# A change to a kernel

A Trainium2 kernel in raw Bass. Each change is traced through the code before it is run; then its result is given, and at the end why.

## The inputs

From the reference program:

~~~python
D_MODEL = 2048
BATCH = 1
SEQ = 256
DEPTH = 1
PLE_DIM = 256
MIX_WIDTH = D_MODEL
HG_KEY = 128
HG_VAL = 128
HG_WIDTH = MIX_WIDTH // 2
HG_HEADS = HG_WIDTH // HG_KEY
ATT_HEAD_DIM = 128
ATT_WIDTH = MIX_WIDTH - HG_WIDTH
ATT_HEADS = ATT_WIDTH // ATT_HEAD_DIM
DILATED_BRANCHES = ((128, 1), (512, 4), (2048, 16))
ATT_BLOCK = 128
CHUNK = 64
D_FF = 5632
CONV_WIDTH = 3
EPS = 1e-6
IN_SIZES = (HG_WIDTH, HG_WIDTH, HG_WIDTH, HG_WIDTH, ATT_WIDTH, ATT_WIDTH, ATT_WIDTH)
IN_COLS = sum(IN_SIZES)
MEM_LEN = 256
HEAD_DIM = 128
N_CONV_GROUPS = 4
CONV_W = N_CONV_GROUPS * HEAD_DIM
CONV_K = 31
N_FOX_HEADS = 8
FOX_W = N_FOX_HEADS * HEAD_DIM
N_MEM_HEADS = 4
MEM_W = N_MEM_HEADS * HEAD_DIM
MIX_W = CONV_W + FOX_W + MEM_W
Q_BLOCK = 128
FORGET_BIAS_INIT = 2.0
D_IN = 3 * CONV_W + 4 * FOX_W + N_FOX_HEADS + 2 * MEM_W
_drawn_inputs = setup_inputs
def setup_inputs(seed=0):
    out = dict(first_inputs(seed))
    for name, value in second_inputs(seed + 1).items():
        if name != "x":
            out[name + "_2"] = value
    return out
def setup_inputs(seed=0):
    import zlib
    import numpy as np
    out = dict(_drawn_inputs(seed))
    spreads = {}
    factors = {'conv_b': 3.489,
     'mem_2': 3.391,
     'norm_g_2': 4.972,
     'mem_norm_g_2': 8.0,
     'b_f_2': 64.0,
     'conv_b_2': 39.043,
     'conv_ln_g_2': 42.152,
     'conv_ln_b_2': 171.871,
     'w_mem_kv_2': 3.228}
    for name, (base, spread) in spreads.items():
        noise = np.random.default_rng([zlib.crc32(name.encode()), seed]).standard_normal(out[name].shape)
        drawn = base * np.exp(spread * noise) if base else spread * noise
        out[name] = __import__('jax').numpy.asarray(drawn.astype(out[name].dtype))
    for name, factor in factors.items():
        out[name] = (out[name] * factor).astype(out[name].dtype)
    return out
~~~

## The kernel

This version passes the check below. Parts that the changes do not touch are left out, as marked.

~~~python
from contextlib import ExitStack
import numpy as np
import concourse.bass as bass
from concourse import mybir
F32 = mybir.dt.float32
F32R = mybir.dt.float32r
BF16 = mybir.dt.bfloat16
U8 = mybir.dt.uint8
ALU = mybir.AluOpType
ACT = mybir.ActivationFunctionType
AX_X = mybir.AxisListType.X
P = 128
T = 256
D = 2048
KT = D // P
HEADS = 8
MEM_HEADS = 4
GROUPS = 4
TAPS = 31
FF = 5632
FT = FF // P
# ... lines 22 to 25 left out
SCALE = float(P) ** -0.5
# ... lines 27 to 32 left out
MASKED = -1e30
# ... lines 34 to 36 left out
G_UP, U_UP = 80, 80
G_DOWN, U_DOWN = 168, 168
G_PE = 232
G_AHEAD = 238
G_PG, U_PG = 234, 184
# ... lines 42 to 50 left out
TILES_OUT = KT - 4
# ... lines 52 to 78 left out
def build(nc, a, out):
    with ExitStack() as ctx:
        def sem(name):
            return ctx.enter_context(nc.semaphore(name))
# ... lines 83 to 104 left out
        ident = sb("ident", [P, P])
        ones = sb("ones", [P, P])
# ... lines 107 to 109 left out
        tmp = sb("tmp", [P, 2, T])
        rstd = sb("rstd", [P, T])
# ... lines 112 to 117 left out
        mult = sb("mult", [P, 3 * P], BF16)
        bias_att = sb("bias_att", [P, 3 * P], BF16)
# ... lines 120 to 124 left out
        act_a = sb("act_a", [P, KT, 2 * T], F32R)
# ... lines 126 to 132 left out
        xs_mix = big[:, 0:KT, :]
# ... lines 134 to 155 left out
        aqT = work1("aqT", [P, T])
        akT = work1("akT", [P, T])
# ... lines 158 to 235 left out
        ps = ctx.enter_context(nc.psum_tensor("ps", [P, 2, 2 * T], F32))
        ps_lev = ctx.enter_context(nc.psum_tensor("ps_lev", [P, 2, 2, T], F32))
        ps_sc = ctx.enter_context(nc.psum_tensor("ps_sc", [P, 2 * T], F32))
        ps_t = ctx.enter_context(nc.psum_tensor("ps_t", [P, 2 * T], F32))
        bank_a = ctx.enter_context(nc.psum_tensor("bank_a", [P, 2 * T], F32))
        ps_a, ps_cross = bank_a[:, 0:T], bank_a[:, T:T + P]
        bank_b = ctx.enter_context(nc.psum_tensor("bank_b", [P, 2 * T], F32))
        ps_b = bank_b[:, 0:T]
# ... lines 244 to 249 left out
        S = {}
        def s(name):
            if name not in S:
                S[name] = sem(name)
            return S[name]
# ... lines 255 to 280 left out
        def wait(eng, name, n):
            if not (isinstance(n, int) and n == 0):
                eng.wait_ge(s(name), n)
# ... lines 284 to 314 left out
        def _(sp):
# ... lines 316 to 327 left out
            def constant(dst, name, done="consts_in"):
                full = tuple(slice(None) for _ in dst.shape)
                sp.dma_start(dst[full], a[name]).then_inc(s(done), 16)
# ... lines 331 to 391 left out
        def _(act):
            chain = Chain(act, scalar_step)
            link = chain.link
            def ahead_hi():
                act.wait_ge(w_landed[G_AHEAD % NS], landings(0, NS, G_AHEAD, 0))
                act.wait_ge(w_used, G_AHEAD - NS + 1)
                act.activation(whi[:, G_AHEAD % NS, :], ahead[:, :], ACT.Copy).then_inc(w_hi, 1)
            def hi(start, i, per, j, cells=KT):
                slot = (start + j) % NS
                act.wait_ge(w_landed[slot], landings(i, per, start, j))
                act.activation(whi[:, slot, 0:cells * P], stage[:, slot, 0:cells * P], ACT.Copy).then_inc(w_hi, 1)
            def evac(u, b, ahead=0, bank=None):
                act.wait_ge(w_used, u + ahead + 1)
                act.wait_ge(out_free, u + 1)
                act.activation(small[:, b, :], (ps[:, b, :] if bank is None else bank)[:, T:2 * T], ACT.Copy).then_inc(small_ready, 1)
# ... lines 407 to 418 left out
            def split_hi(dst, src, done, scale=1.0):
                act.activation(dst, src, ACT.Copy, scale=scale).then_inc(step(done, 0)[0] if done in steps else s(done), 1)
# ... lines 421 to 424 left out
            act.activation(dummy[:, 1:2], dummy[:, 0:1], ACT.Copy).then_inc(small_ready, FIRST)
# ... lines 426 to 430 left out
            def quarter_hi(c):
                act.wait_ge(s("xg"), (c + 1) * KT // QUARTERS)
                act.activation(act_a[:, quarter(c), 0:T], xg[:, quarter(c), :], ACT.Copy).then_inc(s("xs_x_hi"), 1)
# ... lines 434 to 438 left out
            for k in range(WHOLE, KT, 2):
                await_chunk(act, k)
                act.activation(three_hi[:, k:k + 2, :, :], three[:, k:k + 2, :, :], ACT.Copy).then_inc(s("three_hi"), 1)
                for c in (k, k + 1):
                    act.activation(act_a[:, c, 0:T], h[:, c, :], ACT.Copy, scale=x_gain[:, c:c + 1]).then_inc(s("xs_x_hi"), 1)
            squared(2)
            act.wait_ge(w_landed[3], 16)
            act.activation(whi[:, 3, WHOLE * P:], stage[:, 3, WHOLE * P:], ACT.Copy).then_inc(s("three_hi"), 1)
            act.activation(whi[:, 3, 0:WHOLE * P], stage[:, 3, 0:WHOLE * P], ACT.Copy).then_inc(w_hi, FIRST + 1)
            squared(3)
            hi(G_MIX, 0, 8, 4)
            norm(rstd[:, :], "x", ps_a)
            act.preload_act_table_set("exp_and_others")
            def mem_hi(tiles):
                for k in tiles:
                    split_hi(xs_mem[:, k, 0:T], mem_raw[:, k, :], "xs_mem_hi", column("mem_norm_g_2", k))
            def attention_turned(n):
                wait(act, "p_turned", n + 1)
# ... lines 457 to 463 stand in the diff
            def tanh(e, x, lin, done, i, scale=1.0):
                wait(act, lin, i + 1)
                act.activation(e[:, :], x[:, :], ACT.Tanh, scale=scale).then_inc(s(done), 1)
            def turned(dst, ready, done, i):
                wait(act, ready, i + 1)
                act.activation(dst[:, :, :], ps_t[:, 0:T].rearrange("p (a b) -> p a b", a=2), ACT.Copy).then_inc(s(done), 1)
# ... lines 470 to 473 left out
            def cross(i):
                wait(act, "lev_ready", i * 5 + 5)
                act.activation(sT[:, P:2 * P], ps_cross, ACT.Copy).then_inc(s("cross_ready"), 1)
# ... lines 477 to 496 left out
            def second_head():
# ... lines 498 to 503 left out
                act.activation(ones_r[:, :], ones[:, :], ACT.Copy).then_inc(event("ones_rounded")[0], 1)
# ... lines 505 to 584 left out
            for j in range(4):
                act.wait_ge(w_used, U_OUT + j + 1)
                act.wait_ge(out_free, U_OUT + j + 1)
                act.activation(small[:, j % 2, :], out_banks[j][:, T:2 * T], ACT.Copy).then_inc(small_ready, 1)
# ... lines 589 to 612 left out
            def split_gated(pair):
                act.wait_ge(s("gv_done"), pair + 1)
                act.activation(big[:, bass.ds(pair, 1), 0:T], cy[:, 1:2, :], ACT.Copy).then_inc(s("xs_g_hi"), 1)
# ... lines 616 to 739 left out
            def fox_turned(n):
                wait(act, "fp_turned", n + 1)
                act.activation(fpT[:, 0:3 * P], ps_t[:, 0:3 * P], ACT.Copy).then_inc(s("fpT_ready"), 1)
            def fox_out(n):
                wait(act, "fo_done", n + 1)
                act.activation(xs_y[:, bass.ds(GROUPS + n, 1), 0:T], fo[:, :].unsqueeze(1), ACT.Copy).then_inc(s("fo_hi"), 1)
# ... lines 746 to 773 left out
            def fox_values_kept(gr):
# ... lines 775 to 777 left out
                for t in range(2):
                    act.activation(fvfour[:, t, :], wide_banks[t], ACT.Copy, scale=cols[:, 28 + t:29 + t]).then_inc(s("fvtok_ready"), 1)
# ... lines 780 to 805 left out
            def memory_turned(n):
                act.wait_ge(s("mp_turned"), n + 1)
                act.activation(fpT[:, :], ps_t[:, :], ACT.Copy).then_inc(s("mpT_ready"), 1)
            def memory_out(n):
                act.wait_ge(s("mo_done"), n + 1)
                act.activation(xs_y[:, GROUPS + HEADS + n, 0:T], fo[:, :], ACT.Copy).then_inc(s("mo_hi"), 1)
            for n in range(MEM_HEADS):
# ... lines 813 to 828 left out
                act.activation(fvtok[:, :, :], ps_b.rearrange("p (a b) -> p a b", a=2), ACT.Copy).then_inc(s("mvtok_ready"), 1)
            act.wait_ge(s("cl_ready"), GROUPS)
            act.activation(usq[:, :, :], uc[:, :, :], ACT.Tanh, scale=0.5).then_inc(event("cl_sig")[0], 1)
            for k in range(GROUPS):
# ... lines 833 to 836 left out
                if k == 0:
                    act.wait_ge(*event("cs_ready"))
                    act.activation(xs_cv[:, :, 0:T], uc[:, :, :], ACT.Copy).then_inc(s("xs_cv_hi"), 1)
# ... lines 840 to 854 left out
            act.activation(token_rest[:, :], bank_b[:, :], ACT.Copy).then_inc(event("rest_kept")[0], 1)
            def token_root_made(half, src):
# ... lines 857 to 865 left out
                act.activation(cols[:, 6 + half:7 + half], cols[:, 4 + half:5 + half], ACT.Exp, scale=-0.5).then_inc(event(f"root_{half}")[0], 1)
                act.wait_ge(*event(f"root_{half}"))
                act.wait_ge(*event(f"gained_{half}"))
                act.activation(o_out[:, half, TILES_OUT * P:], token_gained[:, half, :], ACT.Copy,
                               scale=cols[:, 6 + half:7 + half]).then_inc(event(f"out_{half}")[0], 1)
# ... lines 871 to 875 left out
            act.activation(token_rows[:, :], bank_b[:, 0:P], ACT.Copy).then_inc(event("rows_kept")[0], 1)
        @block.vector
        def _(dve):
            chain = Chain(dve, vector_step)
            link = chain.link
            def lo(start, i, per, j, cells=KT):
                dve.wait_ge(w_hi, i * per + (start + j + 1))
                slot = (start + j) % NS
                part = slice(0, cells * P)
                dve.tensor_tensor(wlo[:, slot, part], stage[:, slot, part], whi[:, slot, part].bitcast(F32),
                                  ALU.subtract).then_inc(w_lo, 1)
            def ahead_lo():
                dve.wait_ge(w_hi, G_AHEAD + 1)
                dve.tensor_tensor(wlo[:, G_AHEAD % NS, :], ahead[:, :], whi[:, G_AHEAD % NS, :].bitcast(F32),
                                  ALU.subtract).then_inc(w_lo, 1)
            def add(u, b, dst=None, bank=None):
                dve.wait_ge(small_ready, u + 1)
                dve.tensor_tensor(tmp[:, b, :] if dst is None else dst, (ps[:, b, :] if bank is None else bank)[:, 0:T], small[:, b, :],
                                  ALU.add).then_inc(out_free, 1)
            def scaled(u, b, dst, done, by=None, factor=None):
                dve.wait_ge(out_free, u + 3)
                by = rstd[:, :] if by is None else by
                if factor is None:
                    dve.tensor_tensor(dst, tmp[:, b, :], by, ALU.mult).then_inc(s(done), 1)
                else:
                    dve.scalar_tensor_tensor(out=dst, in0=tmp[:, b, :], scalar=factor, in1=by,
# ... lines 902 to 910 stand in the diff
            link(dve.memset(eps[:, :], EPS))
            dve.memset(dummy[:, :], 0.0).then_inc(out_free, FIRST)
            dve.memset(warm[:, :], 0.0).then_inc(out_free, 2)
# ... lines 914 to 920 left out
            def quarter_lo(c):
                dve.wait_ge(s("xg"), (c + 1) * KT // QUARTERS)
                dve.wait_ge(s("xs_x_hi"), c + 1)
                dve.tensor_tensor(act_a[:, quarter(c), T:2 * T], xg[:, quarter(c), :],
                                  act_a[:, quarter(c), 0:T].bitcast(F32), ALU.subtract).then_inc(s("xs_x"), 1)
# ... lines 926 to 936 left out
            for n, k in enumerate(range(WHOLE, KT, 2)):
                dve.wait_ge(s("three_hi"), n + 1)
                dve.tensor_tensor(three_lo[:, k:k + 2, :, :], three[:, k:k + 2, :, :], three_hi[:, k:k + 2, :, :].bitcast(F32),
                                  ALU.subtract).then_inc(s("three_lo"), 1)
                for c in (k, k + 1):
                    dve.wait_ge(s("xs_x_hi"), c - WHOLE + 3)
                    dve.scalar_tensor_tensor(out=act_a[:, c, T:2 * T], in0=h[:, c, :], scalar=x_gain[:, c:c + 1],
                                             in1=act_a[:, c, 0:T].bitcast(F32), op0=ALU.mult, op1=ALU.subtract).then_inc(s("xs_x"), 1)
            squares_joined(2)
            dve.wait_ge(s("three_hi"), WHOLE // 2 + 1)
            dve.tensor_tensor(wlo[:, 3, WHOLE * P:], stage[:, 3, WHOLE * P:], whi[:, 3, WHOLE * P:].bitcast(F32),
                              ALU.subtract).then_inc(s("three_lo"), 1)
            dve.wait_ge(w_hi, FIRST + 1)
            dve.tensor_tensor(wlo[:, 3, 0:WHOLE * P], stage[:, 3, 0:WHOLE * P], whi[:, 3, 0:WHOLE * P].bitcast(F32),
                              ALU.subtract).then_inc(w_lo, FIRST + 1)
# ... lines 952 to 956 left out
            middle, half, ex = cols[:, 16:24], cols[:, 24:32], cols[:, 8:16]
            link(dve.tensor_tensor(ex, column("lb", 0, HEADS), column("lb", 0, HEADS), ALU.subtract))
            link(dve.tensor_scalar(ex, ex, 1.0, None, ALU.add))
            link(dve.tensor_tensor(ex, ex, ex, ALU.subtract))
            link(dve.tensor_scalar(half, ex, -0.5, 0.5, ALU.mult, ALU.add))
            link(dve.tensor_tensor(middle, ex, half, ALU.add))
            dve.wait_ge(*event("x_norm"))
            dve.tensor_tensor(hfx[:, :], first_outputs[0], rstd[:, :], ALU.mult).then_inc(s("hf_lin"), 1)
            dve.scalar_tensor_tensor(out=hqx[:, :], in0=first_outputs[1], scalar=0.5, in1=rstd[:, :],
                                     op0=ALU.mult, op1=ALU.mult).then_inc(s("hq_lin"), 1)
            dve.tensor_tensor(iT[:, :], first_outputs[2], rstd[:, :], ALU.mult).then_inc(s("i_ready"), 1)
            def mem_lo(tiles):
                for k in tiles:
                    dve.wait_ge(*step("xs_mem_hi", k + 1))
                    dve.scalar_tensor_tensor(out=xs_mem[:, k, T:2 * T], in0=mem_raw[:, k, :],
                                             scalar=column("mem_norm_g_2", k), in1=xs_mem[:, k, 0:T].bitcast(F32),
                                             op0=ALU.mult, op1=ALU.subtract).then_inc(s("xs_mem"), 1)
            def recurrence_gain(n):
# ... lines 975 to 977 left out
                dve.tensor_tensor(osq_lo[:, :], osq[:, :], osq_hi[:, :].bitcast(F32), ALU.subtract).then_inc(s("osq_split"), 1)
            def recurrence_variance(n):
                wait(dve, "o_summed", n + 1)
                dve.tensor_scalar(var[:, :], ps_a, 1.0 / P, EPS, ALU.mult, ALU.add).then_inc(s("var_ready"), 1)
            def recurrence_gated(n):
# ... lines 983 to 991 stand in the diff
                dve.tensor_tensor(osb[:, 0:P], on1[:, 0:P], var[:, 0:P], ALU.mult).then_inc(s("o_done"), 1)
                dve.tensor_tensor(osb[:, T - 1:P - 1:-1], on1[:, P:T], var[:, P:T], ALU.mult).then_inc(s("o_done"), 1)
            def recurrence_split(n):
                wait(dve, "o_hi", n + 1)
                dve.tensor_tensor(xs_mix[:, bass.ds(n, 1), T:2 * T], osb[:, :].unsqueeze(1),
                                  xs_mix[:, bass.ds(n, 1), 0:T].bitcast(F32), ALU.subtract).then_inc(s("mix_done"), 1)
            diag = sT[:, :].rearrange("p (c t) -> p c t", c=3)[:, 0:3:2, :]
            def place_levels(i, levels):
                for n in levels:
                    if n % 2 == 0:
                        wait(dve, "lev_ready", i * 5 + n // 2 + 1)
                    wait(dve, "lev_used", i * LEVELS + n)
                    dve.memset(dummy[:, 0:1], 0.0)
                    made = ps_lev[:, n // 2 % 2, n % 2, :]
                    if n == 0:
                        dst, mask, made = diag, *(x.rearrange("p (c t) -> p c t", c=2) for x in (lmask[:, n, :], made))
                    else:
                        m = 2 ** (n - 1)
                        dst, mask = query_half(sT[:, :], m, 2 * P), query_half(lmask[:, n, :], m)
                        made = made[:, 0:P].rearrange("p (c b m) -> p c b m", c=2, m=m)
                    dve.copy_predicated(dst, mask, made).then_inc(s("lev_used"), 1)
            def decay_made(i, levels=5):
# ... lines 1014 to 1016 left out
                link(dve.tensor_scalar(pfx[:, :], ef[:, :], cols[:, bass.ds(24 + i, 1)], cols[:, bass.ds(16 + i, 1)],
# ... lines 1018 to 1023 left out
            def attention_max(i):
                wait(dve, "sc_ready", i + 1)
# ... lines 1026 to 1042 left out
            def first_head():
# ... lines 1044 to 1049 left out
                add(u + 3, 1)
                lo(G_MIX, 0, 8, 6)
                queries_scaled(u + 3, 1)
                dve.wait_ge(s("i_ready"), 1)
# ... lines 1054 to 1060 stand in the diff
                lo(G_MIX, 0, 8, 8)
                dve.wait_ge(s("ak_ready"), 1)
                add(u + 6, 0)
                scaled(u + 6, 0, hgx[:, :], "hg_lin", factor=0.5)
# ... lines 1065 to 1068 left out
            def second_head():
# ... lines 1070 to 1073 left out
                place_levels(0, range(4))
# ... lines 1075 to 1080 left out
                place_levels(0, range(4, LEVELS))
# ... lines 1082 to 1111 left out
            def mixers_head(i, before, memory=True, behind=0):
# ... lines 1113 to 1125 left out
                add(u + 3, 1 - behind)
                lo(start, i, 8, 6)
                queries_scaled(u + 3, 1 - behind)
                add(u + 4, behind)
# ... lines 1130 to 1138 stand in the diff
                    place_levels(i, range(4, LEVELS))
                attention_max(i)
                recurrence_normed(before)
                add(u + 6, behind)
# ... lines 1143 to 1146 left out
                if memory:
                    place_levels(i, range(4, LEVELS))
                attention_weights(i)
                if memory:
                    add(u + 7, 1 - behind, dst=mkv[:, bass.ds(i, 1), :].squeeze(1))
# ... lines 1152 to 1219 left out
            def split_gated(pair):
                dve.wait_ge(s("xs_g_hi"), pair + 1)
                dve.tensor_tensor(big[:, bass.ds(pair, 1), T:2 * T], cy[:, 1:2, :],
                                  big[:, bass.ds(pair, 1), 0:T].bitcast(F32), ALU.subtract).then_inc(s("xs_g"), 1)
# ... lines 1224 to 1267 left out
            for k in range(2):
                dve.wait_ge(s("xs_p_hi"), k + 1)
                dve.tensor_tensor(xs_p[:, k, T:2 * T], p_raw[:, k, :], xs_p[:, k, 0:T].bitcast(F32),
                                  ALU.subtract).then_inc(s("xs_p"), 1)
# ... lines 1272 to 1279 left out
            def split_h2(n):
                part = y_parts[n]
                dve.wait_ge(s("xs_h_hi"), n + 1)
                dve.tensor_tensor(xs_h[:, part, T:2 * T], h[:, part, :],
                                  xs_h[:, part, 0:T].bitcast(F32), ALU.subtract).then_inc(s("xs_h"), 1)
# ... lines 1285 to 1516 left out
            def halves_scaled(half):
# ... lines 1518 to 1520 left out
                for c in range(OUT_PARTS - half):
                    made = o_out[:, half, c * n * P:(c + 1) * n * P].rearrange("p (k t) -> p k t", t=P)
                    dve.tensor_tensor(made, h4[:, c * n:(c + 1) * n, half * P:(half + 1) * P], by, ALU.mult).then_inc(s("o_ready"), 1)
# ... lines 1524 to 1535 left out
        def _(pool):
# ... lines 1537 to 1581 left out
            def token_norm(i, first=False):
                for q in range(4):
# ... lines 1584 to 1587 left out
                    pool.tensor_tensor(upb[:, q % 2, 2:T + 2], src, rstd[:, :], ALU.mult).then_inc(s("up_ready"), 1)
# ... lines 1589 to 1616 left out
            def add_tap(i, j):
                made = (sg_c, usq)[j % 2]
                for half in range(2):
                    pair = slice(2 * half, 2 * half + 2)
                    pool.wait_ge(s("product_made"), i * 16 + 4 * j + 2 * half + 2)
                    if not (isinstance(i, int) and j == 1):
                        pool.wait_ge(s("product_added"), i * 8 + 2 * (j - 1) + half - 1)
                    pool.tensor_tensor(uc[:, pair, :], uc[:, pair, :], made[:, pair, :], ALU.add).then_inc(s("product_added"), 1)
            def masked_bias(i):
                wait(pool, "fox_max", i)
                pool.tensor_tensor(fox_bias[:, 0:P].unsqueeze(1), c_wide[:, bass.ds(i, 1), 0:P],
                                   bias_fox[:, 0:P].unsqueeze(1), ALU.add).then_inc(s("fox_bias"), 1)
                pool.tensor_tensor(fox_bias[:, P:3 * P].unsqueeze(1), c_wide[:, bass.ds(i, 1), :],
                                   bias_fox[:, P:3 * P].unsqueeze(1), ALU.add).then_inc(s("fox_bias"), 1)
# ... lines 1631 to 1650 left out
            pool.tensor_tensor(o_out[:, 1, late * P:TILES_OUT * P].rearrange("p (k t) -> p k t", t=P), h4[:, late:, P:T],
                               token_rows.unsqueeze(1).to_broadcast([P, TILES_OUT - late, P]), ALU.mult).then_inc(s("o_last"), 1)
        @block.tensor
        def _(pe):
            def product(slot, c, act, bank, start, stop):
                dst = ps[:, bank, :] if isinstance(bank, int) else bank
                pe.matmul(dst, whi[:, slot, c * P:(c + 1) * P], act, start=start, stop=False)
                return pe.matmul(dst[:, T:2 * T], wlo[:, slot, c * P:(c + 1) * P], act[:, 0:T],
                                 start=False, stop=stop)
            def cells(slot, bank, xs, order, opens=True, closes=True, ready=None):
                for n, c in enumerate(order):
                    if ready is not None:
                        ready(c)
                    ins = product(slot, c, xs[:, c, :], bank, opens and n == 0, closes and n == len(order) - 1)
                return ins
# ... lines 1666 to 1668 left out
            def whole(start, i, per, j, u, bank, xs, order=tuple(range(KT)), ready=None):
                await_block(start, i, per, j, u)
                cells((start + j) % NS, bank, xs, order, ready=ready).then_inc(w_used, 1)
            def column_sums(dst, srcs, waits, done):
                for n, src in enumerate(srcs):
                    pe.wait_ge(*waits(n))
                    ins = pe.matmul(dst, ones[:, :], src, start=n == 0, stop=n == len(srcs) - 1)
                ins.then_inc(event(done)[0], 1)
            def turn(dst, src, done, inc=1):
                ins = pe.transpose(dst, src, ident[:, :])
                if inc:
                    ins.then_inc(s(done), 1)
            def masked_scores(q, k):
                for t, (c0, c1) in enumerate(((0, P), (P, 3 * P))):
# ... lines 1683 to 1688 stand in the diff
            def recurrence_summed(n):
                wait(pe, "gained", n + 1)
                wait(pe, "osq_split", n + 1)
# ... lines 1692 to 1698 left out
            def attention_out(n):
                wait(pe, "pT_ready", n + 1)
                weighted(ps_b, avtok, pT).then_inc(s("att_out"), 1)
            def part_rows(part, parts):
                return slice(part * P // parts, (part + 1) * P // parts)
            def part_queries(t, part, parts, n):
                if n == LEVELS - 1:
                    return t[:, part_rows(part, parts)]
                return t.rearrange("p (c r m) -> p r c m", c=2, r=parts)[:, part]
            def levels(i, which):
                for n in which:
# ... lines 1710 to 1713 left out
                    if n == 0:
                        for c in range(2):
                            for part in range(4):
                                rows, tile = part_rows(part, 4), part_rows(4 * c + part, 4)
                                ins = pe.matmul(ps_lev[rows, 0, 0, tile], kk[:, tile], qq[:, tile], start=True, stop=True)
                    elif n < LEVELS:
                        parts = 4 if n < LEVELS - 2 else 2
                        for part in range(parts):
                            rows = part_rows(part, parts)
                            ins = pe.matmul(part_queries(ps_lev[rows, n // 2 % 2, n % 2, 0:P], part, parts, n), lev_in[:, n - 1, rows],
                                            part_queries(lev_in[:, n - 1, P:T], part, parts, n), start=True, stop=True)
                    else:
                        ins = pe.matmul(ps_cross, lev_in[:, n - 1, 0:P], lev_in[:, n - 1, P:T], start=True, stop=True)
                    if n % 2 or n == LEVELS:
                        ins.then_inc(s("lev_ready"), 1)
# ... lines 1729 to 1732 left out
            def early_levels(i):
                wait(pe, "fk_ready", i + 1)
                wait(pe, "q_ready", i + 1)
# ... lines 1736 to 1745 stand in the diff
                turn(ps_t[:, 0:P], avT[:, 0:P], None, 0)
                turn(ps_t[:, P:T], avT[:, P:T], "av_turned")
            def recurrence_weighted(i):
                wait(pe, "lev_used", (i + 1) * LEVELS)
# ... lines 1750 to 1756 left out
            def first_head():
# ... lines 1758 to 1762 left out
                for k in range(KT):
# ... lines 1764 to 1769 left out
                    for g, dst in enumerate(first_outputs):
                        if k < WHOLE:
                            ins = pe.matmul(dst, three[:, k, g, :], xg[:, k, :], start=k == 0, stop=False)
                        else:
                            pe.matmul(dst, three_hi[:, k, g, :], act_a[:, k, 0:T], start=False, stop=False)
                            pe.matmul(dst, three_hi[:, k, g, :], act_a[:, k, T:2 * T], start=False, stop=False)
                            ins = pe.matmul(dst, three_lo[:, k, g, :], act_a[:, k, 0:T], start=False, stop=k == KT - 1)
                    if k in freed:
                        ins.then_inc(w_used, 1)
# ... lines 1779 to 1785 left out
                whole(G_MIX, 0, 8, 4, u + 4, 0, act_a)
                whole(G_MIX, 0, 8, 5, u + 5, 1, act_a)
                value_turned(0)
                whole(G_MIX, 0, 8, 6, u + 6, 0, act_a)
                attention_scores(0)
                attention_value_turned(0)
            def second_head():
                start, u = G_MIX - 1, U_MIX + 7
                whole(start, 1, 8, 0, u, 1, act_a)
                early_levels(0)
                attention_turned(0)
                whole(start, 1, 8, 1, u + 1, 0, act_a)
                attention_out(0)
                levels(0, range(4, LEVELS + 1))
                whole(start, 1, 8, 2, u + 2, 1, act_a)
                recurrence_weighted(0)
                whole(start, 1, 8, 3, u + 3, 0, act_a)
                pe.wait_ge(*event("ones_rounded"))
                recurrence_summed(0)
# ... lines 1805 to 1812 stand in the diff
                start, u = G_MIX - 2 - behind, U_MIX + i * 8 - 2 - behind
                whole(start, i, 8, 0, u, behind, act_a)
                recurrence_weighted(before)
                attention_turned(before)
                whole(start, i, 8, 1, u + 1, 1 - behind, act_a)
                whole(start, i, 8, 2, u + 2, behind, act_a)
                whole(start, i, 8, 3, u + 3, 1 - behind, act_a)
                recurrence_summed(before)
# ... lines 1821 to 1828 stand in the diff
                    levels(i, range(4, LEVELS + 1))
                else:
                    last_block(start, i, u, behind)
                attention_value_turned(i)
                if memory:
                    pe.wait_ge(s("xs_mem"), KT)
                    whole(start, i, 8, 7, u + 7, 1 - behind, xs_mem)
# ... lines 1836 to 1840 left out
                mixers_head(n + 2, n + 1)
            mixers_head(HEADS - 2, HEADS - 3, memory=False)
            mixers_head(HEADS - 1, HEADS - 2, memory=False, behind=1)
            late = (HEADS - 1, 2 * HEADS - 1)
# ... lines 1845 to 1851 stand in the diff
            await_block(G_OUT, 0, 0, 1, U_OUT + 1)
            cells((G_OUT + 1) % NS, 1, xs_mix, known[:first], closes=False)
            recurrence_summed(HEADS - 1)
            attention_turned(HEADS - 1)
            cells((G_OUT + 1) % NS, 1, xs_mix, known[first:half], opens=False, closes=False)
            attention_out(HEADS - 1)
# ... lines 1858 to 1864 stand in the diff
            cells((G_OUT + 2) % NS, out_banks[2], xs_mix, (*known[4:], *late), opens=False).then_inc(w_used, 1)
            whole(G_OUT, 0, 0, 3, U_OUT + 3, out_banks[3], xs_mix)
            with pe.Fori(0, 3) as i:
                for j in range(4):
                    whole(G_OUT + 4, i, 4, j, U_OUT + 4 + 4 * i + j, j % 2, xs_mix)
# ... lines 1870 to 1873 left out
            for j in range(1, 4):
                whole(G_FILL, 0, 0, j, U_FILL + j, j % 2, xs_mem)
            for part in (slice(0, KT // 2), quarter(2), quarter(3)):
                for j, bank in enumerate(wide_banks):
                    if part.start == 0:
                        pe.wait_ge(w_lo, G_UP + j + 1)
                    ins = cells((G_UP + j) % NS, bank, act_a, range(KT)[part], opens=part.start == 0, closes=part.stop == KT,
                                ready=None if j else lambda c: pe.wait_ge(s("xs_u"), c + 1))
                    if part.stop == KT:
                        ins.then_inc(w_used, 1)
# ... lines 1884 to 1895 left out
            with pe.Fori(0, KT // 2) as i:
                for j in range(8):
# ... lines 1898 to 1903 left out
                    for c in range(DOWN_CELLS):
                        k = DOWN_CELLS * part + c
                        ins = product((G_DOWN + j) % NS, c, big[:, k, :], bank, k == 0, k == FT - 1)
                    ins.then_inc(w_used, 1)
# ... lines 1908 to 1910 left out
            def parts(g, outs, last, per, xs, pairs_from=None):
                pe.wait_ge(w_lo, g + 1)
                for o in outs:
# ... lines 1914 to 1922 left out
                    for c in range(per):
# ... lines 1924 to 1927 left out
                        ins = pe.matmul(place, wlo[:, g % NS, cell], x_hi, start=False, stop=c == per - 1)
                    ins.then_inc(w_used if o == last else part_made, 1)
# ... lines 1930 to 1934 left out
            for part in (slice(0, KT // 2), *y_parts[2:]):
# ... lines 1936 to 1938 left out
                for j in range(3 if opens else 2):
# ... lines 1940 to 1942 left out
                    for c in range(KT)[part]:
                        if not j:
                            pe.wait_ge(s("xs_h"), c // 4 + 1 if c < KT // 2 else c // 2 - 1)
                        ins = product((G_PG + j) % NS, c, xs_h[:, c, :], gate_banks[j], opens and c == 0, c == KT - 1)
                    if part.stop == KT:
                        ins.then_inc(w_used, 1)
# ... lines 1949 to 1964 left out
            for j in range(2, 2 * GROUPS):
                whole(G_CONV, 0, 0, j, U_CONV + j, j % 2, act_a)
                if j == 2 * GROUPS - 3:
                    pe.wait_ge(*event("wfg_ready"))
                    for k in range(KT):
                        rows = part_rows(k % 4, 4)
                        ins = pe.matmul(ps_t[rows, 0:T], wfg_rows[:, k, :], h[:, k, :], start=k < 4, stop=k >= KT - 4)
                    ins.then_inc(event("fl_parts")[0], 1)
# ... lines 1973 to 1983 left out
            def fox_values(gr, before=None):
                for j in range(FOX_GROUP):
                    g = fox_values_block(gr) + j
                    pe.wait_ge(w_lo, g + 1)
                    for c in range(KT // FOX_GROUP):
                        k = j * (KT // FOX_GROUP) + c
                        cell = slice(c * FOX_CELLS, (c + 1) * FOX_CELLS)
                        for t in range(2):
# ... lines 1992 to 1994 left out
                            ins = pe.matmul(wide_banks[t], x_lo, whi[:, g % NS, cell], start=False, stop=k == KT - 1)
                    ins.then_inc(w_used, 1)
# ... lines 1997 to 2004 left out
            def fox_head(i, before=None):
# ... lines 2006 to 2016 left out
                masked_scores(fqT, fkT).then_inc(s("fsc_ready"), 1)
# ... lines 2018 to 2034 left out
            for n in range(MEM_HEADS):
# ... lines 2036 to 2047 left out
                for t in range(2):
                    ins = pe.matmul(ps_sc[:, t * T:t * T + T], fqT[:, t * P:t * P + P], mkv[:, n, :], start=True, stop=True)
                ins.then_inc(s("msc_ready"), 1)
# ... lines 2051 to 2066 left out
            order = tuple(range(GROUPS, KT)) + tuple(range(GROUPS))
# ... lines 2068 to 2071 left out
            def tokens(j, half, last=False, part=range(KT // 4)):
                slot = (G_OUT2 + TILES_OUT + j) % NS
                pe.wait_ge(w_lo, G_OUT2 + TILES_OUT + j + 1)
                for c in part:
# ... lines 2076 to 2080 left out
                    ins = pe.matmul(wide_banks[half], x_lo, whi[:, slot, cell], start=False, stop=k == KT - 1)
                if last:
                    ins.then_inc(event(f"tokens_{half}")[0], 1)
            def roots_spread(half):
                pe.wait_ge(*event(f"root_{half}"))
                pe.matmul((ps_sc, ps_t)[half][:, 0:P], cols[:, 6 + half:7 + half].to_broadcast([P, P]), ident[:, :], start=True, stop=True).then_inc(event(f"spread_{half}")[0], 1)
# ... lines 2087 to 2105 left out
            pe.matmul(bank_b[:, 0:P], cols[:, 7:8].to_broadcast([P, P]), ident[:, :], start=True, stop=True).then_inc(event("spread_twice")[0], 1)
def kernel(**inputs):
    import concourse.bacc as bacc
    from concourse.bass_utils import run_bass_kernel_spmd
    f32, b16 = np.float32, mybir.dt.np(BF16)
# ... lines 2111 to 2142 left out
    wfg = np.ascontiguousarray(fl.reshape(KT, P, HEADS).transpose(1, 0, 2))
    bfox = get["b_f_2"].reshape(HEADS, 1)
    cw = np.stack([vector(x) for x in (*get["conv_w"][0], get["conv_b"][0])], axis=2)
    cw = np.stack([cw[:, :FT], cw[:, FT:]], axis=2).reshape(P, 8 * FT)
    taps = np.stack([vector(x) for x in get["conv_w_2"][0]], axis=2).reshape(P, GROUPS * TAPS)
    vec = np.concatenate([
# ... lines 2149 to 2152 left out
    t, k = np.arange(T)[:, None], np.arange(T)[None, :]
    def tiles(m):
        return np.ascontiguousarray(np.concatenate([m[:P, :P], m[P:, :]], axis=1))
    dist = t - k
    turned = np.concatenate([np.arange(P), np.arange(P, T)[::-1]])
    count = sum(((dist >= 0) & (dist <= w) & (dist % d == 0)).astype(f32) for w, d in ((128, 1), (512, 4), (2048, 16)))
    one = np.arange(P)
# ... lines 2160 to 2163 left out
    lmask = np.stack([np.concatenate([m, m.T], axis=1) for m in lmask], axis=1).astype(b16)
    arrays = {
        "xT": np.concatenate([vector(get["ln_mix_pre"]), features(get["x"][0]).reshape(P, KT * T)], axis=1),
        "x_turned": np.concatenate([vector(get["ln_mix_pre"]), features(get["x"][0][turned]).reshape(P, KT * T)], axis=1),
# ... lines 2168 to 2175 stand in the diff
    drams, sent = {}, {}
    for name, x in arrays.items():
        sent[f"in_{name}"] = np.ascontiguousarray(x)
        drams[name] = nc.dram_tensor(f"in_{name}", x.shape, mybir.dt.from_np(x.dtype), kind="ExternalInput").ap()
# ... lines 2180 to 2184 left out
    tiles = got[:, :, :TILES_OUT * P].reshape(2, P, TILES_OUT, P).transpose(0, 3, 2, 1).reshape(T, TILES_OUT * P)
    tokens = got[:, :, TILES_OUT * P:].reshape(T, TOKEN_CELLS)
    return np.ascontiguousarray(np.concatenate([tiles, tokens], axis=1)).reshape(1, T, D)
~~~

## The check

Each version is built for the chip and then run in the instruction-level simulator with its race detector on. The run must end, and the outputs must be finite and agree with the reference within bounds. A version can fail by a data race, a semaphore race, a deadlock, NaN or inf, wrong values, a read of memory that it has not written, or a refusal by the build. The simulator fills memory that was never written with NaN and refuses most reads of bytes that still belong to an earlier tile.

## Change 1, to the kernel above

~~~diff
--- before.py
+++ after.py
@@ -457,7 +457,8 @@
                 act.activation(pT[:, :], ps_t[:, 0:3 * P], ACT.Copy).then_inc(s("pT_ready"), 1)
             def attention_out(n):
                 wait(act, "att_out", n + 1)
-                act.activation(xs_mix[:, bass.ds(HEADS + n, 1), 0:T], ps_b.unsqueeze(1), ACT.Copy).then_inc(s("att_hi"), 1)
+                for half, order in ((slice(0, P), slice(0, P)), (slice(P, T), slice(T - 1, P - 1, -1))):
+                    act.activation(xs_mix[:, bass.ds(HEADS + n, 1), half], ps_b[:, order].unsqueeze(1), ACT.Copy).then_inc(s("att_hi"), 1)
             def recurrence_out(n):
                 wait(act, "o_done", 2 * n + 2)
                 act.activation(xs_mix[:, bass.ds(n, 1), 0:T], osb[:, :].unsqueeze(1), ACT.Copy).then_inc(s("o_hi"), 1)
@@ -902,9 +903,8 @@
                                              op0=ALU.mult, op1=ALU.mult).then_inc(s(done), 1)
             def queries_scaled(u, b):
                 dve.wait_ge(out_free, u + 3)
-                for half, dst in ((slice(0, P), aqT[:, 0:P]), (slice(P, T), aqT[:, T - 1:P - 1:-1])):
-                    dve.scalar_tensor_tensor(out=dst, in0=tmp[:, b, half], scalar=SCALE, in1=rstd[:, half],
-                                             op0=ALU.mult, op1=ALU.mult).then_inc(s("aq_ready"), 1)
+                dve.scalar_tensor_tensor(out=aqT[:, :], in0=tmp[:, b, :], scalar=SCALE, in1=rstd[:, :],
+                                         op0=ALU.mult, op1=ALU.mult).then_inc(s("aq_ready"), 1)
             def twice_gated(e, x, tanh_done, n):
                 dve.wait_ge(s(tanh_done), n)
                 link(dve.scalar_tensor_tensor(out=e, in0=e, scalar=1.0, in1=x, op0=ALU.add, op1=ALU.mult))
@@ -983,9 +983,11 @@
                 recurrence_gain(n)
                 recurrence_variance(n)
             def attention_split(n):
-                wait(dve, "att_hi", n + 1)
-                dve.tensor_tensor(xs_mix[:, bass.ds(HEADS + n, 1), T:2 * T], ps_b.unsqueeze(1),
-                                  xs_mix[:, bass.ds(HEADS + n, 1), 0:T].bitcast(F32), ALU.subtract).then_inc(s("att_split"), 1)
+                for half, order, low in ((slice(0, P), slice(0, P), slice(T, T + P)),
+                                         (slice(P, T), slice(T - 1, P - 1, -1), slice(T + P, 2 * T))):
+                    wait(dve, "att_hi", 2 * n + 1 + half.start // P)
+                    dve.tensor_tensor(xs_mix[:, bass.ds(HEADS + n, 1), low], ps_b[:, order].unsqueeze(1),
+                                      xs_mix[:, bass.ds(HEADS + n, 1), half].bitcast(F32), ALU.subtract).then_inc(s("att_split"), 1)
             def recurrence_normed(n):
                 wait(dve, "gained", n + 1)
                 wait(dve, "o_norm", n + 1)
@@ -1054,7 +1056,7 @@
                 add(u + 4, 0)
                 lo(G_MIX, 0, 8, 7)
                 scaled(u + 4, 0, akT[:, :], "ak_ready")
-                dve.wait_ge(s("aq_ready"), 2)
+                dve.wait_ge(s("aq_ready"), 1)
                 add(u + 5, 1)
                 scaled(u + 5, 1, avT[:, :], "av_ready")
                 link(dve.memset(sT[:, :], 0.0))
@@ -1130,9 +1132,9 @@
                 lo(start, i, 8, 7)
                 scaled(u + 4, behind, akT[:, :], "ak_ready")
                 recurrence_variance(before)
-                place_levels(i, range(4))
                 attention_split(before)
                 add(u + 5, 1 - behind)
+                place_levels(i, range(4))
                 lo(start, i, 8, 8)
                 scaled(u + 5, 1 - behind, avT[:, :], "av_ready")
                 if not memory:
@@ -1683,6 +1685,15 @@
                     rows, n = slice(t * P, t * P + P), c1 - c0
                     ins = pe.matmul(ps_sc[:, c0:c1], q[:, rows], k[:, 0:n], start=True, stop=True)
                 return ins
+            def turned_scores(q, k):
+                for t in range(2):
+                    for part in range(4):
+                        pe.matmul(ps_sc[part_rows(part, 4), t * P:t * P + (P if t else (part + 1) * P // 4)],
+                                  q[:, part_rows(4 * t + part, 4)], k[:, 0:P if t else (part + 1) * P // 4], start=True, stop=True)
+                for part in range(4):
+                    after = P + part * P // 4
+                    ins = pe.matmul(ps_sc[part_rows(part, 4), P + after:3 * P], q[:, part_rows(4 + part, 4)], k[:, after:T], start=True, stop=True)
+                return ins
             def weighted(dst, v, pt):
                 pe.matmul(dst, v[:, 0, :], pt[:, 0:T], start=True, stop=False)
                 return pe.matmul(dst[:, P:T], v[:, 1, :], pt[:, T:3 * P], start=False, stop=True)
@@ -1736,10 +1747,14 @@
                 wait(pe, "lev_used", i * LEVELS)
                 levels(i, range(4))
             def attention_scores(i):
-                wait(pe, "aq_ready", 2 * i + 2)
+                wait(pe, "aq_ready", i + 1)
                 wait(pe, "ak_ready", i + 1)
                 wait(pe, "att_max", i)
-                masked_scores(aqT, akT).then_inc(s("sc_ready"), 1)
+                if isinstance(i, int) and i == 0:
+                    ins = masked_scores(aqT, akT)
+                else:
+                    ins = turned_scores(aqT, akT)
+                ins.then_inc(s("sc_ready"), 1)
             def attention_value_turned(i):
                 wait(pe, "av_ready", i + 1)
                 wait(pe, "vtok_ready", i + 1)
@@ -1805,8 +1820,8 @@
                 whole(start, 1, 8, 4, u + 4, 1, act_a)
                 value_turned(1)
                 whole(start, 1, 8, 5, u + 5, 0, act_a)
+                early_levels(1)
                 attention_scores(1)
-                early_levels(1)
                 last_block(start, 1, u, 1)
                 attention_value_turned(1)
             def mixers_head(i, before, memory=True, behind=0):
@@ -1821,8 +1836,8 @@
                 whole(start, i, 8, 4, u + 4, behind, act_a)
                 attention_out(before)
                 value_turned(i)
+                whole(start, i, 8, 5, u + 5, 1 - behind, act_a)
                 early_levels(i)
-                whole(start, i, 8, 5, u + 5, 1 - behind, act_a)
                 attention_scores(i)
                 if memory:
                     whole(start, i, 8, 6, u + 6, behind, act_a)
@@ -1845,7 +1860,7 @@
             known = [c for c in range(KT) if c not in (*late, HEADS - 2)] + [HEADS - 2]
             first, half = 3, 9
             pe.wait_ge(s("mix_done"), HEADS - 2)
-            pe.wait_ge(s("att_split"), HEADS - 1)
+            pe.wait_ge(s("att_split"), 2 * HEADS - 2)
             await_block(G_OUT, 0, 0, 0, U_OUT)
             cells(G_OUT % NS, 0, xs_mix, known, closes=False,
                   ready=lambda c: c == HEADS - 2 and pe.wait_ge(s("mix_done"), HEADS - 1))
@@ -1858,7 +1873,7 @@
             cells((G_OUT + 1) % NS, 1, xs_mix, known[half:], opens=False, closes=False)
             pe.wait_ge(w_lo, G_OUT + 3)
             cells((G_OUT + 2) % NS, out_banks[2], xs_mix, known[:4], closes=False)
-            pe.wait_ge(s("att_split"), HEADS)
+            pe.wait_ge(s("att_split"), 2 * HEADS)
             pe.wait_ge(s("mix_done"), HEADS)
             for j in range(2):
                 cells((G_OUT + j) % NS, out_banks[j], xs_mix, late, opens=False).then_inc(w_used, 1)
@@ -2168,8 +2183,8 @@
         "memT": features(get["mem_2"][0]), "pT": features(get["p"][0, 0]),
         "w_three": w_three, "w_a": w_a, "w_down": w_down, "w_b": w_b, "wfg": wfg, "bfox": bfox, "vec": vec,
         "g_tail": get["final_g_2"].reshape(1, D)[:, TILES_OUT * P:],
-        "ident": np.eye(P, dtype=f32), "ones": np.ones((P, P), f32), "mult": tiles(count[:, turned]).astype(b16),
-        "bias_att": tiles(np.where(count > 0, 0.0, MASKED)[:, turned]).astype(b16),
+        "ident": np.eye(P, dtype=f32), "ones": np.ones((P, P), f32), "mult": tiles(count[turned][:, turned]).astype(b16),
+        "bias_att": tiles(np.where(count > 0, 0.0, MASKED)[turned][:, turned]).astype(b16),
         "bias_fox": tiles(np.where(dist >= 0, 0.0, MASKED)).astype(b16), "lmask": lmask,
     }
     nc = bacc.Bacc("TRN2", target_bir_lowering=False, num_devices=1, dynamic_dma_scratch_size=1024)
~~~

### Trace

1. The hunks, in order.
- ACT `attention_out`: one copy of `ps_b` becomes two halves, the second read reversed; `att_hi` gets 2 per head.
- DVE `queries_scaled`: one unreversed write of `aqT`; `aq_ready` gets 1 per head.
- DVE `attention_split`: two halves, waits `att_hi` at `2n+1` and `2n+2`; `att_split` gets 2 per head; reads `ps_b` (`bank_b`).
- DVE `first_head`: `aq_ready` wait 2 becomes 1.
- DVE `mixers_head`: `place_levels(i, range(4))` moves after `add(u + 5)`.
- PE: new `turned_scores`, 12 column-tiled matmuls into `ps_sc`.
- PE `attention_scores`: waits `aq_ready` at `i+1`; head 0 uses `masked_scores`, later heads `turned_scores`.
- PE `second_head`: `early_levels(1)` goes before `attention_scores(1)`.
- PE `mixers_head`: `early_levels(i)` goes after block 5.
- PE tail: `att_split` waits become 14 and 16.
- Host: rows of `mult` and `bias_att` are also permuted by `turned`.

2. Counts. `aq_ready`: one increment per head, PE waits 1, 2, ..., 8, DVE waits 1 in `first_head`. These agree. `att_split`: 2 per head over 8 heads gives 16; seven heads give 14. The printed waits match. `att_hi`: head n raises it to `2n+1`, then `2n+2`. Other waits on these semaphores, if any, are in lines left out.

3. Token order. Queries now stay in `turned` order like the keys: query position 128+j is token 255−j, and key position 128+m is token 255−m. The masks are permuted on both axes to match. The output columns 128..255 of `ps_b` are in turned order, and `ps_b[:, T-1:P-1:-1]` puts them back. ACT and DVE use the same `order` for the same half. A negative step already appears on DVE for SBUF; the Trainium skill does not say whether ScalarE accepts a reversed PSUM read.

4. Coverage of `turned_scores`.
- t=0, part p: partitions 32p..32p+31, columns 0..32(p+1), keys 0..32(p+1). Causal keys for those queries are all inside.
- t=1: columns 128..256, keys 0..128, queries 128+32p onward.
- Last loop: `after` = 128, 160, 192, 224; columns 256/288/320/352..384, widths 128, 96, 64, 32, equal to `k[:, after:T]`. Key position m lands at column 128+m, as in `masked_scores`. Causality in turned order needs m ≥ j, so keys from 32p on suffice.

5. Are the skipped columns unwritten? Head 0 runs `masked_scores`, which writes columns 0..384 on all 128 partitions, so later heads find finite older scores there. The Trainium skill, PSUM — Partial Sum Buffer, states that a `first_mm` matmul clears the written-bits and leaves the data readable. Those positions carry `MASKED` in `bias_att` and 0 in `mult`. Every matmul has `start=True, stop=True`, so nothing accumulates. Output start partitions 0/32/64/96 are column tiles, K is 128 throughout, so no two row tiles share the bank. The body of `attention_max` is left out. This suspicion closes on the `i == 0` branch.

6. The PE and DVE reorder in `mixers_head`: is there a cycle?
- PE order: block 4, `attention_out(before)`, `value_turned(i)`, block 5, `early_levels(i)`, `attention_scores(i)`.
- DVE order: `add(u+4)`, `attention_split(before)`, `add(u+5)`, `place_levels(i, range(4))`.
- `add(u+5)` needs `small_ready`, which needs `w_used` from block 5. Block 5 now precedes `early_levels` and does not need `lev_used`.
- `place_levels` needs `lev_ready` from `early_levels(i)`, which waits `lev_used` at `i * LEVELS`, raised by the previous head.
- `attention_scores(i)` needs `aq_ready`, `ak_ready`, both raised before `add(u+5)` on DVE.
Both engines were moved the same way, and no printed wait points backward. In `second_head`, `early_levels(1)` needs `fk_ready`, `q_ready` at 2; their producers are partly left out.

7. `bank_b` between ACT and DVE, by hand for head 0.
- ACT: `wait(act, "att_out", 1)`, copy A reads `ps_b[:, 0:128]`, `att_hi` becomes 1; copy B reads `ps_b[:, 255:127:-1]`, `att_hi` becomes 2. No wait stands between A and B.
- DVE first trip: `half.start // P` = 0, so `wait(dve, "att_hi", 1)`; the subtract then reads `ps_b[:, 0:128]` on all 128 partitions.
- DVE second trip: waits `att_hi` at 2, after copy B.
- Middle head n=3: waits 7 and 8. Last head n=7: waits 15 and 16. The shape is the same.

8. Is DVE's first subtract ordered against ACT's copy B? The wait at `2n+1` is met when copy A completes. Copy B is the next ACT instruction and runs right then. Nothing makes copy B wait on `att_split`, and nothing in `attention_split` makes the first subtract wait for `2n+2`. `bank_b` is `[P, 2*T]` fp32, 512 × 4 = 2048 bytes, exactly one bank, and `ps_b = bank_b[:, 0:T]` puts both halves in it. Both instructions span all four quadrants.

9. Does read against read on disjoint columns matter? The same PSUM page states that any two different engines on one bank and quadrant at once collide, ScalarE read with VectorE read included, whether the bytes are the same or disjoint columns, and that guards must go by bank, not address. Before the change the single ACT read finished, `att_hi` reached `n+1`, and only then did DVE read the bank. The split removes that exclusion. An earlier DVE wait could imply `att_hi` at `2n+2` only through an ACT increment after copy B. The printed neighbours before `attention_split(before)` are `scaled(u+4)` and `recurrence_variance(before)`, which wait on `out_free` and on PE's `o_summed`. `add(u+4)` waits on the evac of block 4, and PE issues `attention_out(before)` after block 4. `place_levels`, which used to stand just before, waited on PE and DVE counts only. The ACT order in the head loop is left out. On the printed lines the two accesses are unordered.

10. SBUF side of the same pair. The first subtract reads `xs_mix[..., 0:128]`, written by copy A and covered by the wait; it writes `T:T+P`, apart from copy B's `P:T`. The second reads `P:T` after `att_hi` at `2n+2`. These are ordered.

11. `ps_sc` reuse: `wait(pe, "att_max", i)` still precedes the new matmuls, keeping DVE's read of the previous scores ahead of them. Dropping one `queries_scaled` instruction removes no wait, since `out_free` at `u + 3` is kept.

12. Weighing. The values, counts and reorder hold on the printed lines. The fault found is the unordered pair on `bank_b`: ACT's copy B against DVE's first subtract, present from head 0 on as a missing ordering, whatever the schedule. Lesser risks are a build refusal of the reversed PSUM read and a complaint about reading older scores in `ps_sc`. The forecast is a PSUM bank conflict reported as a data race in `attention_split`.

Verdict before the run: it fails with a data race (chance of passing: 24 in 100).

### Result

The version failed with a data race.

~~~text
PsumBankConflict: PSUM bank conflict (core 0): DVE READ(bank_b) and the earlier Activation READ(bank_b) both use PSUM bank 7, partitions 0-31, and nothing orders them: the earlier instruction is Activation instruction #113 and engine DVE is only synchronized with Activation instructions through #112.
Prior Instruction I-995 : ACT Activation out=[dt.float32r@big_75_set:R[Activation_tmp_993][[22528, 128], [1, 128]]] in=[dt.float32@bank_b_set+255:[[512, 128], [-1, 128]], 0, 1, 0] func=ActivationFunctionType.Copy  update:S[att_hi]++1
Current Instruction I-2970 : DVE TensorTensor out=[dt.float32r@big_75_set:R[DVE_tmp_2981][[22528, 128], [1, 128]]] in=[dt.float32@bank_b_set:[[512, 128], [1, 128]], dt.float32@big_75_set:R[DVE_tmp_2975][[22528, 128], [1, 128]]] op=AluOpType.subtract  update:S[att_split]++1
~~~

## Trying a fix

Step 8 found it. Activation instruction #113, reading `bank_b_set+255` with step -1, is copy B; DVE's first subtract reads bank 7 synchronized only through #112. `attention_split` must wait for `att_hi` at `2 * n + 2` before either subtract, so that bank 7 has one reader.

~~~diff
--- before.py
+++ after.py
@@ -984,7 +984,7 @@
                 recurrence_variance(n)
             def attention_split(n):
+                wait(dve, "att_hi", 2 * n + 2)
                 for half, order, low in ((slice(0, P), slice(0, P), slice(T, T + P)),
                                          (slice(P, T), slice(T - 1, P - 1, -1), slice(T + P, 2 * T))):
-                    wait(dve, "att_hi", 2 * n + 1 + half.start // P)
                     dve.tensor_tensor(xs_mix[:, bass.ds(HEADS + n, 1), low], ps_b[:, order].unsqueeze(1),
                                       xs_mix[:, bass.ds(HEADS + n, 1), half].bitcast(F32), ALU.subtract).then_inc(s("att_split"), 1)
~~~

Both copies finish before either subtract reads `bank_b`, in every head, and the two halves and all `att_split` counts stay. Copy B waits on nothing from DVE, so the later wait closes no cycle. What remains is a fault hidden behind the first: the moved `place_levels` against left-out ACT or PE lines, the older scores left in `ps_sc`, or a further unordered use of a bank. A pass is the likelier end. Chance of passing: 82 in 100.

The patched version passed the check.

The run confirms that the wait at `2 * n + 2` orders both copies before both subtracts; the patched version was not run on a chip. The patch cures the fault. It gives up only the overlap of copy B with the first subtract, which the bank rule forbids, and keeps every other line of the change. The forecast's risks about `place_levels` and the banks leaned on left-out lines.

## Why change 1 failed

The Trainium skill, PSUM — Partial Sum Buffer, gives the rule: two different engines must not access one bank and quadrant at once, even read against read on disjoint columns. Before the change, `wait(dve, "att_hi", n + 1)` followed the single copy, so the subtract never overlapped it. On a chip (not run), the same page says such an overlap raises a collision error with status 1004, and that colliding readers mostly get wrong data.

The trace in hindsight. The forecast was right, and steps 7 to 9 decided it. Step 12's claim that the missing ordering is present from head 0 on is not borne out by the message. Both instructions in it address `xs_mix` through a register, which points to a looped head, and the lines of `second_head` that would handle head 0 on DVE are left out.

Step 9 rested on left-out ScalarE order; the message shows that, for the reported pair, nothing implied the later wait. Steps 2, 5 and 6 also leaned on left-out lines.

The patched version keeps the reversed ScalarE read of `ps_b`, `turned_scores` and both reorders. Its pass settles step 12's lesser risks (build refusal, older scores in `ps_sc`) and the cycle question for the build and the simulator only.

To carry over. When one engine's access to a PSUM tensor is split into several instructions and another engine uses the same bank and quadrant, check that each access of the other engine is ordered, before or after, against every piece. Here the subtracts follow the copies, so the first subtract has to wait for the count of the last piece, directly or through another wait that implies it. Per-half waits order addresses, but the collision rule goes by bank and quadrant, and it includes reads.
